# A change to a kernel

A Trainium2 kernel in raw Bass. Each change is traced through the code before it is run; then its result is given, and at the end why.

## The inputs

From the reference program:

~~~python
D_MODEL = 1024
BATCH = 1
SEQ = 256
DEPTH = 2
CHUNK = 64
Q_BLOCK = 128
MLA_HEADS = 8
MLA_NOPE = 64
MLA_ROPE = 32
MLA_V = 64
Q_LORA = 384
KV_LORA = 256
ROPE_THETA = 10000.0
SB_HEADS = 8
SB_DIM = 64
C_HEADS = 16
C_DIM = 64
LEFT_CHUNKS = 8
BAND = (LEFT_CHUNKS + 1) * CHUNK
REL_CLIP = 256
D_FF = -(-8 * D_MODEL // (3 * 256)) * 256
EVEN_IN = Q_LORA + KV_LORA + MLA_ROPE + 3 * SB_HEADS * SB_DIM
MIX_EVEN = MLA_HEADS * MLA_V + SB_HEADS * SB_DIM
MIX_ODD = C_HEADS * C_DIM
N_EVEN = (DEPTH + 1) // 2
N_ODD = DEPTH // 2
RMS_EPS = 1e-6
DEPTH_2 = 1
HEAD_DIM = 64
W_BR = D_MODEL // 2
N_BRANCH = 3
H_A = W_BR // HEAD_DIM
MOBA_BLOCK = 256
MOBA_TOPK = 3
MOBA_QCHUNK = 32
DIL_PAIRS = ((128, 1), (512, 4), (2048, 16))
N_DIL = len(DIL_PAIRS)
H_B = W_BR // HEAD_DIM
DIL_QCHUNK = 64
H_C = W_BR // HEAD_DIM
KV_C = 2
SWA_WINDOW = 128
N_BUCKETS = 32
REL_MAX_DIST = 2048
H_TOT = H_A + N_DIL * H_B + H_C
OFF_A = 0
OFF_B = H_A
OFF_C = H_A + N_DIL * H_B
EPS = 1e-6
def setup_inputs(seed=0):
    out = dict(first_inputs(seed))
    for name, value in second_inputs(seed + 1).items():
        if name != "x":
            out[name + "_2"] = value
    return out
def setup_inputs(seed=0):
    import zlib
    import numpy as np
    out = dict(_drawn_inputs(seed))
    spreads = {}
    factors = {'ev_g_cq': 8.0,
     'ev_g_ckv': 6.355,
     'od_rel_bias': 4.66,
     'ln_g_2': 8.0,
     'qk_g_2': 8.0,
     'sinks_2': 189.834,
     'rel_bias_2': 2.863}
    for name, (base, spread) in spreads.items():
        noise = np.random.default_rng([zlib.crc32(name.encode()), seed]).standard_normal(out[name].shape)
        drawn = base * np.exp(spread * noise) if base else spread * noise
        out[name] = __import__('jax').numpy.asarray(drawn.astype(out[name].dtype))
    for name, factor in factors.items():
        out[name] = (out[name] * factor).astype(out[name].dtype)
    return out
~~~

## The kernel

This version passes the check below. Parts that the changes do not touch are left out, as marked.

~~~python
import math
from contextlib import ExitStack
import numpy as np
import concourse.bass as bass
from concourse import mybir
P = 128
TB = 2
S = TB * P
D = 1024
KT = D // P
FF = 2816
FT = 256
# ... lines 13 to 37 left out
        self.bank = 0
# ... lines 39 to 43 left out
def build_program(nc, x, w_in0, w_uq, w_ukv, w_out0, w_qkv, rel_band, w_out1, w_gate, w_up, w_down, g_final,
# ... lines 45 to 51 left out
    with ctx:
        def sb(name, shape, dt=f32):
# ... lines 54 to 59 left out
        oT_hi = sb("oT_hi", [P, KT, S], f32r)
        oT_lo = sb("oT_lo", [P, KT, S], f32r)
# ... lines 62 to 68 left out
        prT = sb("prT", [P, 2, 2, 384])
# ... lines 70 to 73 left out
        m_chunk = sb("m_chunk", [P, S])
# ... lines 75 to 90 left out
        flat_bias = bias[:, :, :, :].rearrange("p a b c -> p (a b c)")
        flat_heads = heads[:, :, :, :].rearrange("p a b c -> p (a b c)")
# ... lines 93 to 102 left out
        keeps = [flat_bias[:, 768 * i:768 * i + 768].rearrange("p (j c) -> p j c", j=2) for i in range(2)]
        sticks = [flat_bias[:, 768 * i:768 * i + 768].rearrange("p (j c) -> p j c", j=2) for i in (2, 3)]
        kT_mla = flat_bias[:, 4352:6400].rearrange("p (t c) -> p t c", t=4)
        k_rot = flat_bias[:, 6400:6464].rearrange("p (b c) -> p b c", b=TB)
        cq = flat_bias[:, 6528:7296].rearrange("p (b c) -> p b c", b=TB)
        ckv = flat_bias[:, 7296:7808].rearrange("p (b c) -> p b c", b=TB)
        q_mla = flat_heads[:, 0:1536].rearrange("p (b n c) -> p b n c", b=TB, c=MLA_QK)
        k_mla = flat_heads[:, 1536:3072].rearrange("p (b n c) -> p b n c", b=TB, c=MLA_QK)
        v_mla = flat_heads[:, 3072:4096].rearrange("p (b c) -> p b c", b=TB)
        window_kvs = flat_bias[:, 5632:6144].rearrange("p (b c) -> p b c", b=TB)
        swish = flat_bias[:, 2048:5120].rearrange("p (i b c) -> p i b c", i=3, b=TB)
        branch_out = flat_logit[:, 0:1024].rearrange("p (b c) -> p b c", b=TB)
        rot_t = flat_heads[:, 4096:4608].rearrange("p (b n c) -> p b n c", b=TB, c=32)
        m_strict = flat_heads[:, 4608:4864]
        head_outs = [heads[:, 0:TB, 32 + 4 * i:36 + 4 * i, :].rearrange("p t n d -> p t (n d)") for i in range(2)]
        window_outs = [flat_bias[:, c0:c0 + 2 * S].rearrange("p (t c) -> p t c", t=2) for c0 in (5120, 6400)]
        ones = flat_heads[:, 4864:5120]
        onehot = flat_heads[0:32, 1792:1792 + REL]
        rel_f = flat_heads[0:40, 0:REL]
        dist_m = flat_heads[0:40, 384:384 + REL]
        thin = flat_heads[0:40, 1024:1024 + P]
        acc = [ctx.enter_context(nc.psum_tensor(f"acc{i}", [P, 512], f32)) for i in range(4)]
        pair_ps = ctx.enter_context(nc.psum_tensor("pair_ps", [P, 2, 512], f32))
        turn_ps = ctx.enter_context(nc.psum_tensor("turn_ps", [P, 2, 512], f32))
        qkT_ps, out_ps = acc[2], acc[3][:, :]
        turn_banks = [turn_ps[:, 0, :], turn_ps[:, 1, :]]
        pair_banks = [pair_ps[:, 0, :], pair_ps[:, 1, :]]
        acc_banks = [acc[0][:, :], acc[1][:, :]]
        stream_banks = {norm: pair_banks + ([acc[0][:, :], acc[2][:, :]] if norm in (FFN0, FFN1) else turn_banks)
                        for norm in (MIX0, FFN0, MIX1, FFN1, LN2)}
        quarters = [(0, 0), (1, 0), (0, 1), (1, 1)]
        input_banks = [(acc[2][:, :], 0, 1), (pair_banks[0], 1, 1), (pair_banks[1], 2, 2), (turn_banks[0], 4, 2),
                       (turn_banks[1], 6, 2)]
        qk_banks = pair_banks + turn_banks
        side_banks = [acc[2][:, :], acc[3][:, :]]
        mla_banks = [pair_banks[0], pair_banks[1], side_banks[0], pair_banks[0], pair_banks[1],
                     turn_banks[0], turn_banks[1], turn_banks[0]]
# ... lines 140 to 145 left out
        v_tiles = [[qkv[:, 2, blk, :].rearrange("p (t c) -> p t c", t=4) for blk in range(TB)],
                   [bias[:, 2, 0:4, P:S], bias[:, 3, 3:7, P:S]]]
        def logit_tile(kind, t):
            return turn_ps if kind != "mla" and t % 2 else pair_ps
        def prob_tile(kind, t):
            return pair_ps if (kind in groups and t % 2) or (kind, t) == ("band", 5) else turn_ps
        def out_bank(kind, t):
# ... lines 153 to 162 stand in the diff
        ident_full = sem("ident_full")
        gains_full = sem("gains_full")
        row_full = [sem(f"row_full{i}") for i in range(3)]
# ... lines 166 to 175 left out
        unit_used = sem("unit_used")
        blk0_done = sem("blk0_done")
        acc_read = sem("acc_read")
        turned = sem("turned")
# ... lines 180 to 199 left out
        prT_act = sem("prT_act")
        prT_dve = sem("prT_dve")
# ... lines 202 to 204 left out
        out_read = sem("out_read")
# ... lines 206 to 239 left out
        def since(e, s, v):
            if isinstance(v, int) and v <= 0:
                return
            e.wait_ge(s, v)
        def key_cols(blk):
            return (slice(0, 128), slice(128, 256)) if blk == 0 else (slice(128, 384), slice(0, 256))
        def back(cols):
            return slice(S - cols.stop, S - cols.start)
# ... lines 248 to 343 left out
        def _(pool):
# ... lines 345 to 358 left out
            pool.dma_start(class_rows[:, P - 1:S - 1], thin[16:32, :]).then_inc(rel_stored, 16)
# ... lines 360 to 374 left out
            for g in range(2, 4):
                pool.wait_ge(unit_used, FFN_UNITS[1] + 2 + 7 * g)
                pool.dma_start(bias[:, g, :, 0:P], bass.AP(class_rows.tensor, 8 * (g - 2) * (S - 1),
                                                           [[1, P], [S - 1, 8], [1, P]])).then_inc(bias_full[g], 16)
# ... lines 379 to 390 left out
        def _(pe):
# ... lines 392 to 466 left out
            def turn(tile, nkt, banks):
                for k in range(nkt):
# ... lines 469 to 471 left out
                    if k % 2 or k == nkt - 1:
                        done.then_inc(turned, 1)
                        n.bank = n.bank + 1
            def turn_part(norm, blk, part):
                for kt in range(4 * part, 4 * part + 4):
                    c0 = (kt % 2) * S + blk * P
                    done = transpose(stream_banks[norm][kt // 2][:, c0:c0 + P], h[:, blk, P * kt:P * kt + P], ident[:, :])
                    if blk == 1 and kt % 2:
                        done.then_inc(turned, 1)
# ... lines 481 to 483 left out
            def turn_input():
# ... lines 485 to 487 left out
                for blk in range(TB):
                    pe.wait_ge(x_loaded[blk], 16)
                    for bank, kt0, m in input_banks:
# ... lines 491 to 493 left out
                        if blk == 1:
                            done.then_inc(turned, 1)
# ... lines 496 to 544 left out
            def logits(kind, t, pair0, turn0):
                if kind in groups:
                    if t < 2:
                        pe.wait_ge(qkT_read, turn0 + (2, 4)[t])
                    if t == 2:
                        pe.wait_ge(prT_act, pair0 + 2)
                        pe.wait_ge(prT_dve, pair0 + 2)
                else:
                    pe.wait_ge(qkT_read, turn0 + (t + 1))
                    if kind in copied_ahead:
                        if t % 2 == 0:
                            since(pe, logit_read, pair0 + t - 1)
                        if t in copied_ahead[kind]:
                            pe.wait_ge(prT_act, pair0 + copied_ahead[kind][t])
                            pe.wait_ge(prT_dve, pair0 + copied_ahead[kind][t])
                    else:
                        since(pe, logit_read, pair0 + t)
                for j in range(2):
                    if kind == "mla":
                        q, k = [tile[0:MLA_QK, t, S * j:S * j + S] for tile in (qkT, kT_mla)]
                    else:
                        q, k = [qkT[HD * j:HD * j + HD, t % 4, S * i:S * i + S] for i in range(2)]
# ... lines 567 to 572 left out
            def turn_probs(kind, t, pair0):
                if kind == "mla" or kind == "band":
# ... lines 575 to 579 left out
                elif kind in read_ahead and t in read_ahead[kind]:
                    pe.wait_ge(logit_read, pair0 + read_ahead[kind][t])
                else:
                    since(pe, prT_act, pair0 + t)
                    since(pe, prT_dve, pair0 + t)
                for j in range(2):
                    for i in range(prob_width(kind) // P):
                        done = transpose(prob_tile(kind, t)[:, j, P * i:P * i + P],
# ... lines 588 to 594 left out
            def values(kind, t, pair0, v_tile=v_tiles[0]):
                pe.wait_ge(prT_act, pair0 + (t + 1))
                pe.wait_ge(prT_dve, pair0 + (t + 1))
                bank = out_bank(kind, t)
                if kind in groups:
# ... lines 600 to 617 stand in the diff
                pe.wait_ge(out_copied, pair0 + 2 * (half + 1) - 16)
                pe.wait_ge(out_read, pair0 + 2 * half)
                for t in range(2):
                    for blk in range(TB):
                        done = transpose(acc[2][:, S * t + P * blk:S * t + P * blk + P], outs[half][:, t, P * blk:P * blk + P],
# ... lines 623 to 634 left out
            def project(widths, middle, end, classes=False):
# ... lines 636 to 638 left out
                x_hi, x_lo = (oT_hi, oT_lo) if classes else (uT_hi, uT_lo)
# ... lines 640 to 648 left out
            def first_turns(qk, pairs=None):
                if pairs is not None:
                    pe.wait_ge(prT_act, pairs)
                    pe.wait_ge(prT_dve, pairs)
# ... lines 653 to 655 left out
            def sort_scales():
                pe.wait_ge(row_scale, 6)
                for i in range(TB):
                    for blk in range(TB):
                        done = mm(acc[2][HD * blk:HD * blk + HD, TB * i:TB * i + TB], ident[:, i:P:TB], norms[:, LN2, 5, :],
                                  start=True, stop=True, skip_group_check=True)
                done.then_inc(scale_sorted, 1)
            def project_and_attend(kind, copied, following, v_tile, v_before, kind_before, qk=None, classes=False):
# ... lines 664 to 674 left out
                def end(s):
# ... lines 676 to 683 left out
                    if s == 2:
                        two_logits(kind, 2, pair0, turn0)
                        pe.wait_ge(acc_read, copied)
# ... lines 687 to 699 left out
            def project_last_and_attend(kind, copied, v_tile, v_before):
# ... lines 701 to 707 left out
                def end(s):
# ... lines 709 to 714 left out
                    if s == 2:
                        two_logits(kind, 2, pair0, turn0)
                        pe.wait_ge(acc_read, copied)
# ... lines 718 to 725 left out
            def gates_and_attend(kind, qk, copied, closing, kind_before, v_before):
                pair0, turn0 = n.pair, n.turn
                def middle(s):
# ... lines 729 to 734 left out
                    if s == 3:
                        two_logits(kind, 2, pair0, turn0)
                        pe.wait_ge(acc_read, copied)
# ... lines 738 to 743 left out
                def end(s):
                    if s == 0:
                        pe.wait_ge(prT_act, pair0)
                        pe.wait_ge(prT_dve, pair0)
# ... lines 748 to 760 left out
            def halves(x_hi, x_lo, kts, width, first, last, between):
                def run(blk):
                    for step in between[blk]:
                        step()
                chunk_unit(x_hi, x_lo, kts, width, first, last, run)
            def chunk_of(width, *between):
                for i, k0 in enumerate((0, 4)):
                    halves(uT_hi, uT_lo, range(k0, k0 + 4), width, k0 == 0, k0 == 4, between[2 * i:2 * i + 2])
            def output_piece(kt0, i, blk, halves=(0, 1), first=False, last=False):
# ... lines 770 to 773 left out
                for k, kt in enumerate((kt0, kt0 + 1)):
                    xh, xl = oT_hi[:, kt, tokens(blk)], oT_lo[:, kt, tokens(blk)]
                    for j, (xp, wp) in enumerate(((xh, wh), (xh, wl), (xl, wh))):
                        for half in halves:
                            done = mm(acc[2 * blk + half][:, :], xp, wp[:, k, 512 * half:512 * half + 512],
                                      start=first and k == 0 and j == 0, stop=last and k == 1 and j == 2)
                return done
            def band_mixer():
                pair0, turn0, copied = n.pair, n.turn, 2 * n.chunk
# ... lines 783 to 788 stand in the diff
                def logs(t):
                    return lambda: logits("band", t, pair0, turn0)
                def probs(t):
                    return lambda: turn_probs("band", t, pair0)
                def vals(t):
                    def run():
                        pe.wait_ge(acc_read, copied + (6 if t < 4 else 12))
                        values("band", t, pair0)
                    return run
                none = ()
# ... lines 799 to 822 stand in the diff
                output_piece(4, 2, 1).then_inc(unit_used, 1)
                n.pair = pair0 + 8
                pe.wait_ge(out_read, n.pair)
                closing_unit(6, 3, FFN1)
            def first_mixer():
# ... lines 828 to 831 left out
                def stick_turns(t0, copied):
                    def run():
                        pe.wait_ge(acc_read, copied)
# ... lines 835 to 844 left out
                    return lambda: turn_probs("sb", t, 0)
                def sb_values(t):
                    def run():
# ... lines 848 to 853 stand in the diff
                    turn(lambda k, blk: cq[:, blk, P * k:P * k + P], 3, side_banks)
                def turn_ckv():
                    pe.wait_ge(acc_read, 8)
                    pe.wait_ge(qkT_read, 3)
                    turn(lambda k, blk: ckv[:, blk, P * k:P * k + P], 2, side_banks)
                def turn_queries(t):
                    def run():
                        if t < 2:
                            pe.wait_ge(qk_ready, 1)
                            pe.wait_ge(logit_read, 4)
                        turn_mla(q_mla, t, t)
                    return run
                def turn_keys(t):
                    pe.wait_ge(acc_read, 16 if t < 2 else 18)
# ... lines 868 to 874 left out
                def out_piece(i, blk, halves=(0, 1), first=False, last=False):
                    return output_piece(order[i], i, blk, halves, first, last)
                none = ()
                unit_in_parts(0, [(k, 1, first_lo, k + 1) for k in range(3)] + [(3, 1, lo_done, 1)])
                unit_in_parts(4, [(0, 2, first_lo, 4), (2, 2, lo_done, 2)], distances)
                n.chunk = n.chunk + 1
                chunk_of(384, none, (stick_turns(0, 2),), (sb_logits(0), sb_logits(1)), none)
                chunk_of(512, none, none, (turn_cq,), (sb_probs(0),))
# ... lines 883 to 905 stand in the diff
                turn_keys(3)
                logits("mla", 2, 4, 8)
                out_piece(1, 0, (1,))
# ... lines 909 to 918 left out
                pe.wait_ge(out_read, 6)
# ... lines 920 to 926 left out
                pe.wait_ge(out_read, 8)
                closing_unit(2, 3, FFN0)
            def swiglu(norm):
# ... lines 930 to 941 left out
                def turn_hidden(c):
                    pe.wait_ge(u_ready, n0 + c + 1)
                    since(pe, turned_lo, b0 + c)
                    turn(lambda k, blk: hid[:, blk, P * k:P * k + P], 2, turn_banks)
# ... lines 946 to 953 left out
                def last_step(c):
# ... lines 955 to 960 left out
                    for k in range(2):
                        if k == 1:
                            turn_hidden(c)
                        xh, xl = oT_hi[:, k, tokens(1)], oT_lo[:, k, tokens(1)]
# ... lines 965 to 1003 left out
            for i in range(3):
                if i:
                    turn_branch(i, turn_banks)
                for half in range(2):
# ... lines 1008 to 1010 left out
                    if step == 1:
                        pe.wait_ge(out_read, n.pair)
# ... lines 1013 to 1018 left out
            pe.wait_ge(acc_read, n.chunk * 2 - 2)
            pe.wait_ge(turned_lo, n.bank)
            proj_half((4, 5), 0, True, False)
            pe.wait_ge(acc_read, n.chunk * 2)
# ... lines 1023 to 1030 left out
        def _(act):
# ... lines 1032 to 1045 left out
            def round_unit(ahead=2, width=UNIT):
# ... lines 1047 to 1049 left out
                activation(w_hi[:, slot, 0:width], w_raw[:, slot, 0:width], ACT.Copy).then_inc(hi_done, 1)
            def raw_target(n, ahead):
                return n.raw_base + ((n.raw_local + ahead) // RING + 1) * 32
            def slot_step(width=UNIT, ahead_exists=True):
                if ahead_exists:
                    round_unit(2, width)
                next_slot()
# ... lines 1057 to 1063 left out
            def split_banks(dst, kt0, nkt, banks, norm=None):
                for k0 in range(0, nkt, 2):
                    m = min(2, nkt - k0)
                    act.wait_ge(turned, n.bank + 1)
                    if norm is None:
                        done = activation(dst[:, kt0 + k0:kt0 + k0 + m, :].rearrange("p k t -> p (k t)"),
                                          banks[k0 // 2][:, 0:m * S], ACT.Copy)
                    else:
                        for k in range(k0, k0 + m):
                            c = GAIN_COL[norm] + k + (kt0 if norm not in (CQ, CKV) else 0)
                            done = activation(dst[:, kt0 + k, :], banks[k0 // 2][:, (k - k0) * S:(k - k0 + 1) * S],
                                              ACT.Copy, scale=gain_T[:, c:c + 1])
# ... lines 1076 to 1107 left out
            def copy_block(blk, copies):
# ... lines 1109 to 1114 left out
                done.then_inc(acc_read, 1)
# ... lines 1116 to 1121 left out
            def plain(dst, width=512, banks=acc[0:2]):
                return lambda blk: [(dst(blk), banks[blk][:, 0:width], ACT.Copy, scale_of(blk))]
            def copy_pair(t):
                bank = qk_banks[t]
                act.wait_ge(qkT_done, n.turn + 1)
                activation(qkT[:, t, 0:S], bank[:, 0:S], ACT.Copy, scale=g_now[:, 0:1])
                activation(qkT[:, t, S:2 * S], bank[:, S:2 * S], ACT.Copy,
                           scale=g_now[:, 1:2]).then_inc(qkT_read, 1)
                n.turn = n.turn + 1
            def keep_odds(t):
# ... lines 1132 to 1134 left out
                since(act, prob_done, t - 1)
# ... lines 1136 to 1144 left out
                        done = activation(pr[:, j, cols], pr[:, j, cols], ACT.Exp,
                                          bias=negmax8[:, blk, head], accum_out=total8[:, blk, head])
                done.then_inc(prob_done, 1)
# ... lines 1148 to 1160 stand in the diff
                later = None
                for done in chunks:
                    for _ in range(2):
# ... lines 1164 to 1168 left out
                        if 2 <= s:
                            activation(parted(oT_hi, s - 2), in_turn(uT_hi, s - 2).bitcast(f32), ACT.Copy).then_inc(parted_hi, 1)
                        s += 1
                    later = done()
            def copy_outputs(kind, half, pair0, outs):
                act.wait_ge(out_done, pair0 + 2 * (half + 1))
                dst, src = outs[half], acc[3][:, :].rearrange("p (t c) -> p t c", t=2)
                if kind == "classes":
                    dst, src = outs[half].rearrange("p t (i c) -> p t c i", c=TB), acc[3][:, :].rearrange("p (t c i) -> p t c i", t=2, c=TB)
                activation(dst, src, ACT.Copy).then_inc(out_copied, 2)
            def group_gains(gains):
                link(activation(g_now[:, :], g_col[:, gains:gains + 2], ACT.Copy))
# ... lines 1181 to 1282 left out
            def heads_copy(half):
                def run(blk):
                    dst = qkv[:, 0:2, blk, 256 * half:256 * half + 256]
                    copy_part(blk, [(dst, acc[blk][:, :].rearrange("p (i c) -> p i c", i=2), ACT.Copy,
                                     scale_of(blk))])
                return run
            def v_copy(blk):
                copy_part(blk, [(qkv[:, 2, blk, :], acc[blk][:, :], ACT.Copy, scale_of(blk))])
            def turned_copy(dst, bank):
                act.wait_ge(qkT_done, n.turn + 1)
                activation(dst, bank[0:dst.shape[0], :], ACT.Copy).then_inc(qkT_read, 1)
                n.turn = n.turn + 1
            def band_mixer():
                pair0 = n.pair
                def turned(t):
                    turned_copy(qkT[:, t % 4, :], qkT_ps[:, :])
                def exps(t):
                    exponentiate("band", t, pair0, 0)
                def probs(t):
                    copy_probs(t, pair0, "band")
                def outs(t):
                    round_two("band", t, pair0, 0)
# ... lines 1305 to 1310 left out
                turned(0)
                slot_step()
                turned(1)
# ... lines 1314 to 1319 left out
                turned(2)
                slot_step()
                turned(3)
                probs(0)
                v_copy(0)
                exps(2)
                v_copy(1)
                slot_step()
                exps(3)
# ... lines 1329 to 1335 stand in the diff
                probs(3)
                slot_step()
                turned(4)
                slot_step()
                turned(5)
# ... lines 1341 to 1346 stand in the diff
                exps(5)
                turned(6)
                slot_step()
                turned(7)
                probs(4)
                v_copy(0)
                exps(6)
                v_copy(1)
# ... lines 1355 to 1366 stand in the diff
                def cq_copy(blk):
                    copy_part(blk, [(cq[:, blk, :], acc[blk][:, 0:384], ACT.Copy, scale_of(blk))])
                def ckv_copy(blk):
                    copy_part(blk, [(ckv[:, blk, :], acc[blk][:, 0:256], ACT.Copy, scale_of(blk)),
                                    (k_rot[:, blk, :], acc[blk][:, 256:288], ACT.Copy, scale_of(blk))])
                def uq_copy(i):
                    def run(blk):
                        copy_part(blk, [(q_mla[:, blk, 4 * i:4 * i + 4, :].rearrange("p n c -> p (n c)"),
                                         acc[blk][:, 0:384], ACT.Copy, scale_of(blk))])
                    return run
                def ukv_copy(i):
                    def run(blk):
                        src = acc[blk][:, :].rearrange("p (n c) -> p n c", c=128)
                        copy_part(blk, [(k_mla[:, blk, 4 * i:4 * i + 4, 0:HD], src[:, :, 0:HD], ACT.Copy, scale_of(blk)),
                                        (v_mla[:, blk, 256 * i:256 * i + 256].rearrange("p (n c) -> p n c", c=HD),
                                         src[:, :, HD:128], ACT.Copy, scale_of(blk))])
# ... lines 1383 to 1407 left out
                split_banks(oT_hi, 0, 3, side_banks, CQ)
# ... lines 1409 to 1429 left out
                scaled_by(CQ)
                slot_step(1024)
                copy = uq_copy(0)
# ... lines 1433 to 1439 stand in the diff
                copy(1)
                n.norm = CKV
                slot_step()
                copy_probs(3, 0, "sb")
                copy = ukv_copy(0)
# ... lines 1445 to 1457 stand in the diff
                mla_copy(5)
                exponentiate("mla", 0, 4, 0)
                mla_copy(6)
# ... lines 1461 to 1476 left out
            def copy_qkv(i, banks=acc[0:2], v_tile=v_tiles[0]):
                def done(between=None):
                    if i < 2:
                        since(act, qkT_done, n.turn)
                    else:
                        since(act, out_done, n.used)
                    copy_chunk(plain(lambda blk: qkv[:, i, blk, :], banks=banks) if i < 2 else
                               lambda blk: [(v_tile[blk], banks[blk][:, :].rearrange("p (t c) -> p t c", t=4), ACT.Copy,
                                             scale_of(blk))], between)
                return done
            def head_norm(i):
                since(act, summed, n.sums)
                act.wait_ge(acc_read, n.chunk * 2)
# ... lines 1490 to 1502 left out
            def window_kv():
                copy_chunk(lambda blk: [(window_kvs[:, blk, :], acc[blk][:, 0:256], ACT.Copy, scale_of(blk))])
                since(act, qkT_done, n.turn)
                act.wait_ge(swish_done, 1)
                since(act, summed, n.sums)
                act.wait_ge(acc_read, n.chunk * 2)
# ... lines 1509 to 1515 left out
            def swiglu():
                n0, b0 = n.written, n.bank
                def gate(c):
                    act.wait_ge(unit_used, n.unit)
                    since(act, u_ready, n0 + c)
# ... lines 1521 to 1525 left out
                def split_hidden(c, kt=0):
                    act.wait_ge(turned, b0 + c + 1)
                    activation(oT_hi[:, kt:kt + 2, :].rearrange("p k t -> p (k t)"), turn_ps[:, 0, :], ACT.Copy)\
# ... lines 1529 to 1552 left out
            def part_of(unit, k0, m, full, hi):
                c = slice(512 * k0, 512 * (k0 + m))
                act.wait_ge(full, 32)
                activation(w_hi[:, unit, c], w_raw[:, unit, c], ACT.Copy).then_inc(hi, 1)
# ... lines 1557 to 1615 left out
            def sigmoid():
                act.wait_ge(acc_read, n.chunk * 2)
# ... lines 1618 to 1629 left out
            def factors(i, lo, hi):
                def run():
                    act.wait_ge(comb_d, i + 1)
                    activation(comb[:, lo:hi, :, :], comb[:, lo:hi, :, :], ACT.Exp).then_inc(comb_a, 1)
                return run
            def gate_exponentials(step):
                since(act, swish_done, 3) if step == 0 else act.wait_ge(gated, step)
# ... lines 1637 to 1662 left out
        def _(dve):
# ... lines 1664 to 1671 left out
            def split_unit(ahead=2, width=UNIT):
                slot = (n.slot + ahead) % RING
                dve.wait_ge(hi_done, n.unit + (ahead + 1))
                v.tensor_tensor(w_lo[:, slot, 0:width], w_raw[:, slot, 0:width],
                                w_hi[:, slot, 0:width].bitcast(f32), ALU.subtract).then_inc(lo_done, 1)
            def slot_step(width=UNIT, ahead_exists=True):
                if ahead_exists:
                    split_unit(2, width)
                n.next_unit()
# ... lines 1681 to 1740 left out
            def maxima(kind, t, pair0, head0, bias_of):
                pr = probs_of(kind, t)
                dve.wait_ge(logit_done, pair0 + (t + 1))
                since(dve, prT_done, pair0 + max(t - 2, 0) if kind != "mla" else pair0)
                if kind == "classes":
                    class_maxima(t, pr[:, :, 0:S].rearrange("p j (b c) -> p j b c", b=TB), pair0, bias_of)
# ... lines 1747 to 1769 left out
            def stick_odds(t):
                pr = logit[:, t % 3, :, :]
                dve.wait_ge(logit_done, t + 1)
                since(dve, prT_done, t - 2)
                for blk in range(TB):
                    cols, mask_cols = key_cols(blk)
                    done = v.scalar_tensor_tensor(pr[:, :, cols], logit_tile("sb", t)[:, :, cols], STICK_TOP,
                                                  m_strict[:, mask_cols].unsqueeze(1).broadcast_to(
                                                      [P, 2, mask_cols.stop - mask_cols.start]), ALU.min, ALU.add)
# ... lines 1779 to 1788 left out
            def stick_weights(t):
                pr = logit[:, t % 3, :, :]
                v.tensor_tensor(pr, pr, sticks[t % 2], ALU.mult).then_inc(prob_done, 1)
# ... lines 1792 to 1798 stand in the diff
                for blk in range(TB):
                    for j in range(2):
                        pr = probs_of(kind, t)[:, j, key_cols(blk)[0]]
                        done = v.tensor_scalar_mul(pr, pr, rtotal[:, t % 2, blk, j:j + 1])
                done.then_inc(normed, 1)
            def outputs(kind, t, pair0, kt0):
                dve.wait_ge(out_hi, pair0 + (t + 1))
                v.tensor_tensor(oT_lo[:, kt0 + t, :], out_bank(kind, t)[:, 0:S],
                                oT_hi[:, kt0 + t, :].bitcast(f32), ALU.subtract).then_inc(out_read, 1)
# ... lines 1808 to 1814 stand in the diff
                v.tensor_scalar_mul(heads[:, :, h0:h0 + 4, :].rearrange("p b (t n) d -> p b t (n d)", t=2),
                                    acc[2][:, :].rearrange("p (t b c) -> p b t c", t=2, b=TB), 1.0).then_inc(out_read, 2)
            def keep_sums(head0):
# ... lines 1818 to 1824 left out
            def band_mixer():
# ... lines 1826 to 1828 left out
                def tops(t):
                    maxima("band", t, pair0, None, table)
                def norm(t):
                    normalise("band", t, pair0)
                def probs(t):
                    copy_probs(t, pair0, "band")
                def outs(t):
                    two_outputs("band", t, pair0, 0)
# ... lines 1837 to 1844 left out
                probs(0)
                slot_step()
                tops(2)
                tops(3)
                norm(2)
                slot_step()
# ... lines 1851 to 1865 stand in the diff
                slot_step()
                tops(6)
                tops(7)
# ... lines 1869 to 1881 stand in the diff
                    if s >= early:
                        slot_step()
                    if s in after_unit:
# ... lines 1885 to 1887 left out
                    if 2 <= s:
                        v.tensor_copy(parted(oT_lo, s - 2), in_turn(uT_lo, s - 2).bitcast(f32)).then_inc(parted_lo, 1)
# ... lines 1890 to 1994 left out
            def first_mixer():
# ... lines 1996 to 2003 left out
                def query_turns():
                    dve.wait_ge(acc_read, 14)
# ... lines 2006 to 2026 left out
                split_banks(oT_hi, oT_lo, 0, 3, side_banks, CQ)
# ... lines 2028 to 2038 left out
                split_banks(uT_hi, uT_lo, 0, 2, side_banks, CKV)
                slot_step(1152)
                latent_scales()
# ... lines 2042 to 2055 stand in the diff
                maxima("mla", 0, 4, 0, mask)
                maxima("mla", 1, 4, 0, mask)
                normalise("mla", 0, 4)
                maxima("mla", 2, 4, 0, mask)
# ... lines 2060 to 2075 left out
            def swiglu(norm):
                n0, b0, e0 = n.handed, n.bank, n.exps
                def gate(c):
# ... lines 2079 to 2086 left out
                    since(dve, turned, b0 + c)
                    v.tensor_tensor(hid, up_ps, hid_g, ALU.mult).then_inc(u_ready, 1)
                def split_hidden(c, kt=0):
                    dve.wait_ge(turned_hi, b0 + c + 1)
                    lo, hi = [t[:, kt:kt + 2, :].rearrange("p k t -> p (k t)") for t in (oT_lo, oT_hi)]
                    v.tensor_tensor(lo, turn_ps[:, 0, :], hi.bitcast(f32), ALU.subtract).then_inc(turned_lo, 1)
# ... lines 2093 to 2115 left out
            def part_of(unit, k0, m, hi, count, lo):
                c = slice(512 * k0, 512 * (k0 + m))
                dve.wait_ge(hi, count)
                v.tensor_tensor(w_lo[:, unit, c], w_raw[:, unit, c], w_hi[:, unit, c].bitcast(f32), ALU.subtract)\
                    .then_inc(lo, 1)
# ... lines 2121 to 2254 left out
            for i in range(3):
                if i:
                    split_banks(oT_hi, oT_lo, 4 * (i % 2), 4, turn_banks)
                for half in range(2):
# ... lines 2259 to 2271 left out
                    dve.wait_ge(acc_read, 68 + 4 * step)
# ... lines 2273 to 2333 left out
~~~

## The check

Each version is built for the chip and then run in the instruction-level simulator with its race detector on. The run must end, and the outputs must be finite and agree with the reference within bounds. A version can fail by a data race, a semaphore race, a deadlock, NaN or inf, wrong values, a read of memory that it has not written, or a refusal by the build. The simulator fills memory that was never written with NaN and refuses most reads of bytes that still belong to an earlier tile.

## Change 1, to the kernel above

~~~diff
--- before.py
+++ after.py
@@ -153,10 +153,14 @@
             if kind in groups:
                 return acc[3][:, S * (t % 2):S * (t % 2) + S]
             if kind in ("sb", "band"):
-                return two_outs(t - t % 2)[:, S * (t % 2):S * (t % 2) + S]
+                return two_outs(kind, t - t % 2)[:, S * (t % 2):S * (t % 2) + S]
             return pair_banks[t % 2] if kind == "mla" else out_ps
-        def two_outs(t):
-            return acc[3][:, :] if t < 4 else pair_banks[t // 2 - 2]
+        def two_outs(kind, t):
+            return {"sb": turn_banks, "band": [acc[2][:, :], acc[3][:, :]] + pair_banks}[kind][t // 2]
+        more_probs = {"sb": [flat_bias[:, 3072:3840], flat_bias[:, 1536:2304]], "band": [flat_heads[:, 0:768], flat_heads[:, 768:1536]]}
+        more_probs = {kind: [x.rearrange("p (j c) -> p j c", j=2) for x in xs] for kind, xs in more_probs.items()}
+        def turned_probs(kind, t):
+            return more_probs[kind][t % 2] if kind in more_probs and t % 4 > 1 else prT[:, t % 2, :, :]
         copied_ahead = {"band": {3: 1, 5: 4, 7: 5}, "sb": {3: 2}}
         read_ahead = {"band": {0: 2, 1: 4, 4: 6, 5: 7, 6: 8}, "sb": {0: 2, 2: 4}}
         x_loaded = [sem(f"x_loaded{i}") for i in range(TB)]
@@ -600,18 +604,16 @@
                     since(pe, out_copied, pair0 + (t - t % 2) - 16)
                 elif kind == "mla":
                     since(pe, out_read, pair0 + t - 1)
-                elif t < 4:
-                    since(pe, out_read, pair0 + t - t % 2)
                 for blk in range(TB):
                     for j in range(2):
                         c0 = P * (t % 4) + HD * j
                         v = v_mla[:, blk, c0:c0 + HD] if kind == "mla" else value_columns(t, blk, c0, v_tile)
                         if kind == "classes":
                             done = mm(bank[HD * j:HD * j + HD, P * blk:P * blk + P], v,
-                                      prT[:, t % 2, j, P * blk:P * blk + P], start=True, stop=True, skip_group_check=True)
+                                      turned_probs(kind, t)[:, j, P * blk:P * blk + P], start=True, stop=True, skip_group_check=True)
                             continue
                         done = mm(bank[HD * j:HD * j + HD, P * blk:S], v,
-                                  prT[:, t % 2, j, S * blk:S * blk + S - P * blk],
+                                  turned_probs(kind, t)[:, j, S * blk:S * blk + S - P * blk],
                                   start=blk == 0, stop=blk == 1, skip_group_check=True)
                 done.then_inc(out_done, 1)
             def turn_outputs(half, pair0, outs):
@@ -783,6 +785,8 @@
                 def turned(t, after):
                     def run():
                         pe.wait_ge(acc_read, copied + after)
+                        if t == 6:
+                            pe.wait_ge(out_read, pair0 + 2)
                         since(pe, qkT_read, turn0 + t)
                         turn_tokens(t, qkT_ps[:, :])
                     return run
@@ -799,24 +803,23 @@
                 chunk_of(512, none, none, none, none)
                 chunk_of(512, none, (turned(0, 2),), (turned(1, 2),), (logs(0), logs(1)))
                 chunk_of(512, none, (turned(2, 4),), (turned(3, 4), probs(0)), (logs(2), logs(3)))
-                chunk_of(512, none, (probs(1),), (vals(0), vals(1)), (probs(2),))
-                chunk_of(512, (probs(3),), (turned(4, 8),), (turned(5, 8),), (logs(4), logs(5), vals(2), vals(3)))
+                chunk_of(512, none, (probs(1),), none, (probs(2),))
+                chunk_of(512, (probs(3),), (turned(4, 8),), (turned(5, 8),),
+                         (logs(4), logs(5), vals(0), vals(1), vals(2), vals(3)))
                 chunk_of(512, none, (turned(6, 10),), (turned(7, 10), probs(4)), (logs(6), logs(7)))
                 probs(5)()
                 pe.wait_ge(out_read, pair0 + 4)
                 pe.wait_ge(qkT_read, turn0 + 8)
                 pe.wait_ge(lo_done, n.unit + 1)
                 output_piece(0, 0, 1, first=True)
-                pe.wait_ge(prT_act, pair0 + 6)
-                pe.wait_ge(prT_dve, pair0 + 6)
-                vals(4)()
-                vals(5)()
                 probs(6)()
                 output_piece(0, 0, 0, first=True).then_inc(unit_used, 1)
                 probs(7)()
                 output_piece(2, 1, 0)
-                vals(6)()
-                vals(7)()
+                pe.wait_ge(prT_act, pair0 + 6)
+                pe.wait_ge(prT_dve, pair0 + 6)
+                for t in range(4, 8):
+                    vals(t)()
                 output_piece(2, 1, 1).then_inc(unit_used, 1)
                 pe.wait_ge(out_read, pair0 + 6)
                 output_piece(4, 2, 0)
@@ -848,6 +851,9 @@
                         pe.wait_ge(acc_read, 10)
                         values("sb", t, 0)
                     return run
+                def all_turned():
+                    pe.wait_ge(prT_act, 4)
+                    pe.wait_ge(prT_dve, 4)
                 def turn_cq():
                     pe.wait_ge(acc_read, 4)
                     pe.wait_ge(qkT_read, 2)
@@ -883,23 +889,24 @@
                 chunk_of(288, (sb_probs(1),), (stick_turns(2, 6),), none, (sb_logits(2), sb_logits(3)))
                 chunk_of(512, none, none, (turn_ckv,), none)
                 pe.wait_ge(turned_lo, n.bank - 1)
-                halves(oT_hi, oT_lo, range(3), 384, True, True, (none, (sb_values(0), sb_values(1))))
+                halves(oT_hi, oT_lo, range(3), 384, True, True, (none, none))
                 halves(oT_hi, oT_lo, range(3), 384, True, True, ((sb_probs(2),), none))
                 pe.wait_ge(turned_lo, n.bank)
                 halves(uT_hi, uT_lo, range(2), 512, True, True, ((sb_probs(3),), none))
                 halves(uT_hi, uT_lo, range(2), 512, True, True,
-                       ((sb_values(2), sb_values(3)), (turn_queries(0), turn_queries(1))))
+                       ((all_turned, sb_values(0), sb_values(1), sb_values(2), sb_values(3)), (turn_queries(0), turn_queries(1))))
                 turn_queries(2)()
                 turn_queries(3)()
                 turn_keys(0)
                 pe.wait_ge(lo_done, n.unit + 1)
-                pe.wait_ge(out_read, 4)
+                pe.wait_ge(out_read, 2)
                 pe.wait_ge(qkT_read, 4 + 3)
                 out_piece(0, 1, first=True)
                 turn_keys(1)
                 logits("mla", 0, 4, 8)
                 pe.wait_ge(acc_read, 18)
                 out_piece(0, 0, first=True).then_inc(unit_used, 1)
+                pe.wait_ge(out_read, 4)
                 turn_keys(2)
                 logits("mla", 1, 4, 8)
                 out_piece(1, 0, (0,))
@@ -1148,13 +1155,13 @@
             def copy_probs(t, pair0, kind):
                 act.wait_ge(prT_done, pair0 + (t + 1))
                 width = prob_width(kind)
-                activation(prT[:, t % 2, 0, 0:width], prob_tile(kind, t)[:, 0, 0:width], ACT.Copy).then_inc(prT_act, 1)
+                activation(turned_probs(kind, t)[:, 0, 0:width], prob_tile(kind, t)[:, 0, 0:width], ACT.Copy).then_inc(prT_act, 1)
             def round_outputs(kind, t, pair0, kt0):
                 act.wait_ge(out_done, pair0 + (t + 1))
                 activation(oT_hi[:, kt0 + t, :], out_bank(kind, t)[:, 0:S], ACT.Copy).then_inc(out_hi, 1)
             def round_two(kind, t, pair0, kt0):
                 act.wait_ge(out_done, pair0 + (t + 2))
-                activation(oT_hi[:, kt0 + t:kt0 + t + 2, :].rearrange("p k t -> p (k t)"), two_outs(t), ACT.Copy)\
+                activation(oT_hi[:, kt0 + t:kt0 + t + 2, :].rearrange("p k t -> p (k t)"), two_outs(kind, t), ACT.Copy)\
                     .then_inc(out_hi, 2)
             def project(chunks, early=0):
                 s = 0
@@ -1329,7 +1336,6 @@
                 probs(1)
                 slot_step()
                 copy = heads_copy(0)
-                outs(0)
                 copy(0)
                 probs(2)
                 copy(1)
@@ -1341,6 +1347,7 @@
                 copy = heads_copy(1)
                 copy(0)
                 exps(4)
+                outs(0)
                 outs(2)
                 copy(1)
                 slot_step()
@@ -1355,12 +1362,12 @@
                 probs(5)
                 exps(7)
                 slot_step()
+                probs(6)
+                slot_step()
+                probs(7)
                 outs(4)
-                probs(6)
-                slot_step()
-                probs(7)
-                slot_step()
                 outs(6)
+                slot_step()
                 n.pair = pair0 + 8
                 slot_step()
             def first_mixer():
@@ -1433,7 +1440,6 @@
                 copy(0)
                 copy(1)
                 slot_step(1024)
-                round_two("sb", 0, 0, 4)
                 copy_probs(2, 0, "sb")
                 copy = uq_copy(1)
                 copy(0)
@@ -1445,13 +1451,14 @@
                 copy(0)
                 copy(1)
                 slot_step()
-                round_two("sb", 2, 0, 4)
+                round_two("sb", 0, 0, 4)
                 copy = ukv_copy(1)
                 copy(0)
                 mla_copy(0)
                 mla_copy(1)
                 mla_copy(2)
                 copy(1)
+                round_two("sb", 2, 0, 4)
                 mla_copy(3)
                 mla_copy(4)
                 slot_step()
@@ -1792,7 +1799,7 @@
             def copy_probs(t, pair0, kind):
                 dve.wait_ge(prT_done, pair0 + (t + 1))
                 width = prob_width(kind)
-                v.tensor_copy(prT[:, t % 2, 1, 0:width], prob_tile(kind, t)[:, 1, 0:width]).then_inc(prT_dve, 1)
+                v.tensor_copy(turned_probs(kind, t)[:, 1, 0:width], prob_tile(kind, t)[:, 1, 0:width]).then_inc(prT_dve, 1)
             def normalise(kind, t, pair0):
                 dve.wait_ge(prob_done, pair0 + (t + 1))
                 link(v.reciprocal(rtotal[:, t % 2, :, :], total8[:, :, 2 * (t % 4):2 * (t % 4) + 2]))
@@ -1808,7 +1815,7 @@
             def two_outputs(kind, t, pair0, kt0):
                 dve.wait_ge(out_hi, pair0 + (t + 2))
                 lo, hi = [x[:, kt0 + t:kt0 + t + 2, :].rearrange("p k t -> p (k t)") for x in (oT_lo, oT_hi)]
-                v.tensor_tensor(lo, two_outs(t), hi.bitcast(f32), ALU.subtract).then_inc(out_read, 2)
+                v.tensor_tensor(lo, two_outs(kind, t), hi.bitcast(f32), ALU.subtract).then_inc(out_read, 2)
             def token_outputs(half, pair0, head0):
                 dve.wait_ge(out_turned, pair0 + 2 * (half + 1) - 16)
                 h0 = head0 + 4 * half
@@ -1851,15 +1858,15 @@
                 probs(1)
                 norm(3)
                 slot_step()
-                outs(0)
                 probs(2)
                 slot_step()
                 probs(3)
                 slot_step()
                 tops(4)
                 tops(5)
+                outs(0)
+                outs(2)
                 norm(4)
-                outs(2)
                 slot_step()
                 norm(5)
                 probs(4)
@@ -1869,13 +1876,13 @@
                 probs(5)
                 norm(6)
                 norm(7)
+                probs(6)
+                slot_step()
+                probs(7)
+                slot_step()
                 outs(4)
-                probs(6)
-                slot_step()
-                probs(7)
-                slot_step()
-                slot_step()
                 outs(6)
+                slot_step()
                 n.pair = pair0 + 8
             def project(done, after_unit={}, early=0):
                 for s in range(6):
@@ -2042,14 +2049,14 @@
                 dve.wait_ge(rel_stored, 16 * 3)
                 key_turns()
                 slot_step(1024)
-                two_outputs("sb", 0, 0, 4)
                 copy_probs(2, 0, "sb")
                 slot_step(1024)
                 query_turns()
                 copy_probs(3, 0, "sb")
                 slot_step()
+                two_outputs("sb", 0, 0, 4)
+                slot_step()
                 two_outputs("sb", 2, 0, 4)
-                slot_step()
                 slot_step()
                 mask = lambda t, cols: m_chunk[:, back(cols)].unsqueeze(1).broadcast_to(
                     [P, 2, cols.stop - cols.start])
~~~

### Trace

1. The hunks in order.
- Helpers: `two_outs` takes a kind. "sb" uses turn banks 0 and 1; "band" uses acc2, acc3, pair 0 and pair 1. `turned_probs` sends t%4 in {2,3} to new SBUF views: flat_bias 3072:3840 and 1536:2304 for sb, flat_heads 0:768 and 768:1536 for band.
- `values`: the `out_read` wait for t<4 goes; operands come from `turned_probs`.
- Band `turned(6)`: gains `out_read >= pair0+2`.
- Band PE schedule: values 0-3 sit together in chunk 5; values 4-7 follow `output_piece(2, 1, 0)`.
- First mixer PE: `all_turned` is added, values 0-3 sit together in the last chunk, and the `out_read` wait of 4 is split into 2 and 4.
- ACT and DVE: copies and output reads take the new names and positions.

2. Can the sb values overwrite probabilities in turn_ps? `prob_tile("sb", t)` is turn_ps for every t, and odd logits use it too. `all_turned` waits `prT_act >= 4` and `prT_dve >= 4`, so both readers of all four transposes are complete before `sb_values(0)`. The cq and ckv turns use side banks. Values 0,1 fill bank 0, and 2,3 fill bank 1. ACT reads bank 0 at `out_done >= 2`, after the last write there; DVE follows at `out_hi >= 2`. The removed wait guarded acc3 reuse, which no longer happens in sb.

3. Who next writes those turn banks? `mla_banks` runs pair0, pair1, acc2, pair0, pair1, turn0, turn1, turn0. With four turns for queries, `turn_keys(0)` is pair1, `turn_keys(1)` turn0, `turn_keys(2)` turn1. The wait of 2 precedes keys(1): two_outputs(0) has read turn0. The wait of 4 precedes keys(2): turn1 has been read. Both are covered.

4. `out_piece(0, 1)` now starts at out_read 2. It writes acc2 and acc3. acc2 held mla turn 2, closed by `qkT_read >= 7`. acc3 last held sb token turn 3, covered by the same wait. Its operands are oT tiles order[0] and order[0]+1. The list `order` is left out; if it begins with 4, tiles 4 and 5 are exactly what out_read 2 covers. `out_piece(1, ...)` comes after the wait of 4. That start value stays an unseen point.

5. SBUF for sb. Range 1536:2304 is sticks[0], last read by `stick_weights(2)` on DVE. The t=3 copy waits `prT_done >= 4`, a transpose of the product of `stick_weights(3)`, later on DVE, whose increment of prob_done follows. Range 3072:3840 lies between sticks (ending at 3072) and kT_mla (starting at 4352), clear of k_rot 6400, cq 6528 and ckv 7296. The DMA filling the band table is left out, so nothing printed shows an overlap in time. Each copy writes its own j half, 384 wide, before values read under the same name.

6. Deadlock in the first mixer? DVE runs copy_probs(3), slot x, outputs 0, slot y, outputs 2, slot z, then maxima. ACT runs slot S1, round_two 0, copy(0), mla_copy 0-2, copy(1), round_two 2, mla_copy 3-4, S2, mla_copy(5), exponentiate 0. No slot lies between S2 and exponentiate 0, and the old z preceded maxima, so z needs at most S2 and y at most S1. S1 precedes round_two 0. ACT round_two 0 waits only for PE values(1), in the last chunk's block 0, whose weights the old outputs 2 also required at that same DVE position. round_two 2 asks out_done 4, issued in that step. mla_copy(4) needs only keys(0), issued before any wait on out_read. No cycle appears.

7. Band, acc2 reuse. Chunk 5 order is turned(4), turned(5), logits 4, logits 5, values 0-3. Logits(5) waits `qkT_read >= turn0+6`, so ACT has read turned(5) from acc2 before values(0) writes it. Then turned(6) waits out_read pair0+2, after DVE read acc2. `output_piece(0, 0, 1)` on acc2/acc3 waits out_read pair0+4 and qkT_read turn0+8. acc3 therefore is free as well.

8. Band, pair banks. Logits 6 use pair_ps, and probs(5) uses it too with logit_read 7. Values 4,5 write pair 0 and 6,7 write pair 1, after prT_act and prT_dve reach pair0+6, so both readers of transpose 5 are complete. Values 6,7 do not share a bank with 4,5 read by ACT and DVE.

9. Band, probability buffers. t=0,1 and 4,5 use prT; t=2,3 and 6,7 use flat_heads. The t=4 copy waits its prT_done, from a transpose issued in chunk 6 after values 0-3. The Trainium skill's TensorE page says matmuls start and complete in program order, so values(0) is finished with prT slot 0. The same holds for 5, 6 and 7. Flat_heads 0:1536 held q_mla, dead after the first mixer; the thin rows were stored before `rel_stored` 48. Use of heads in FFN0 is left out.

10. The V tile: values 0-3 read qkv[:, 2], which the second v_copy overwrites. That copy belongs to chunk 6, whose matmuls follow the values. The gate acc_read copied+6 supplies the first V, and +12 the second.

11. Band progress. ACT exps(4) needs tops(4); ACT outs(0), outs(2) need values 1 and 3; DVE does tops 4,5 before outs. The PE values' own waits need no ACT work beyond probs(3), and logits(5) ahead of them needs ACT's turned(5), which precedes outs(0). This runs forward. At the end, DVE has two slots between probs(6) and outs(4); the second pairs with ACT's slot between its own probs(6) and probs(7). ACT outs(4), outs(6) need values 5,7, hence prT_dve pair0+8, given before that DVE slot. They also need `output_piece(2, 1, 0)`, whose unit was split two slots ahead. ACT's slot after outs(6) may need unit_used from `output_piece(2, 1, 1)`, which precedes PE's wait out_read pair0+6. DVE reaches outs(4) before it needs that slot. ACT's last slot, which could need the next unit used, comes after the one that pairs with DVE's slot after outs(6). No loop closes.

12. Legality: new copies are SBUF writes from PSUM by ACT and DVE, one PSUM input each in `two_outputs`, 512 columns per bank. No allocation grows.

13. No fault follows from the printed lines. The riskiest access is values(0) into acc2, closed by logits(5)'s qkT_read wait before it and turned(6)'s new out_read wait after it. What remains is the unseen `order` and unseen tenants of the borrowed SBUF. The forecast is a pass.

Verdict before the run: it passes the check (chance of passing: 84 in 100).

### Result

The version failed with a data race.

~~~text
PsumBankConflict: PSUM bank conflict (core 0): PE WRITE(acc1) and the earlier Activation READ(acc1) both use PSUM bank 1, partitions 0-31, and nothing orders them: the earlier instruction is Activation instruction #312 and engine PE is only synchronized with Activation instructions through #311.
Prior Instruction I-5229 : ACT Activation wait:S[unit_used]>=63 out=[dt.float32@qkv_set+2560:[[3072, 128], [1, 512]]] in=[dt.float32@acc1_set:[[512, 128], [1, 512]], 0, dt.float32@norms_set+75:[[128, 128], [1, 1]], 0] func=ActivationFunctionType.Copy  update:S[acc_read]++1
Current Instruction I-2102 :  PE Matmult out=[dt.float32@acc1_set:[[512, 128], [1, 512]]] in=[dt.float32r@w_hi_set+512:[[6144, 128], [1, 512]], dt.float32r@oT_hi_set:[[2048, 128], [1, 128]]] start_tensor_calc=True stop_tensor_calc=False tile_size=(128, 128) tile_position=(0, 0) 
~~~

## Trying a fix

The prior instruction is the second `v_copy(1)`: it reads acc1 into qkv_set+2560, which is `qkv[:, 2, 1, :]` (2 * 1024 + 512). The current matmul takes w_hi_set+512 and oT_hi_set at 0, so it is half 1 of `output_piece(0, 0, 0, first=True)`. Before the change, `vals(4)()` stood ahead of that piece, and its wait for `acc_read` at `copied + 12` also protected acc0 and acc1. The change moved values 4 and 5 below `output_piece(2, 1, 0)`, and the wait went with them. `probs(6)` likely reaches PE only through `exps(6)`, which ACT issues just before `v_copy(1)`; that fits the gap between #311 and #312. A repair can restore this wait before the first write to acc0 and acc1, without moving the values back. The other early piece, `output_piece(0, 0, 1)`, writes acc2 and acc3, which have their own waits.

~~~diff
--- before.py
+++ after.py
@@ -814,4 +814,5 @@
                 output_piece(0, 0, 1, first=True)
                 probs(6)()
+                pe.wait_ge(acc_read, copied + 12)
                 output_piece(0, 0, 0, first=True).then_inc(unit_used, 1)
                 probs(7)()
~~~

Six chunks of two block copies give `copied + 12`, so both V copies finish before PE overwrites acc0 or acc1. ACT reaches `v_copy(1)` after `exps(6)`, and needs only chunk 6's matmuls and DVE's maxima, none of which follow the new wait on PE; no cycle appears. The first mixer likely ran already. The remaining risk is a second fault later in the band tail, among the moved outputs and slots, or in left-out users of the borrowed SBUF. Chance of passing: 85 in 100.

The patched version passed the check.

The pass confirms that the added wait closes the race; the patched version was not run on a chip. It cures the fault and keeps values 4 to 7 together; given up is any overlap of `output_piece(0, 0, 0)` with `v_copy(1)`. Just before `probs(6)()` would also serve. "needs only chunk 6's matmuls" is too narrow: ACT first waits for chunk 6's transposes too. What #311 is was guessed from left-out lines.

## Why change 1 failed

The Trainium skill's PSUM page gives the rule: two engines' accesses to one bank and quadrant must be ordered, and the hardware does not arbitrate. Before the change the order came from waits ahead of the piece on PE's queue, the one inside `vals` among them. A run on a chip can go wrong, by a collision or by V values overwritten before they are copied; no version was run there.

The trace in hindsight. Step 10 is true but incomplete: "The gate acc_read copied+6 supplies the first V, and +12 the second." It treated the wait only as a supply of V to `values`, and did not ask what else it guarded at its old place. Step 7 checked acc2 and acc3 for `output_piece(0, 0, 1)` and stopped; no step asked who last read acc0 and acc1 before `output_piece(0, 0, 0)`.

The printed code showed the lost wait. `done = mm(acc[2 * blk + half][:, :]` names the banks, `plain` and `v_copy` show ACT reading them, and the diff deletes `vals(4)()` ahead of the piece. Of the waits printed ahead of the piece, `out_read` at pair0+4, `qkT_read` at turn0+8 and `lo_done` among them, none waits for `acc_read` at `copied + 12`. Some lines of `turn_probs` and `output_piece` are left out; that no wait in them covers the copy either is known from the message.

Step 13 is false where it says "No fault follows from the printed lines." and where it says "What remains is the unseen `order` and unseen tenants of the borrowed SBUF." It named values(0) into acc2 as the riskiest access and laid the residual doubt on unseen lines, while the uncovered access was in print.

To carry over. When a call that contains a wait is moved later on an in-order queue, list every instruction that it used to precede and now follows, and check for each PSUM bank and each other piece of memory they use that the earlier conflicting accesses are still ordered before them, by another wait or a chain of waits.
